# A change to a kernel

A Trainium2 kernel in Tile for eight cores. Each change is traced through the code before it is run; then its result is given, and at the end why.

## The inputs

From the reference program:

~~~python
D_MODEL = 1024
BATCH = 1
SEQ = 2048
DEPTH = 1
CHUNK = 64
D_MIX = D_MODEL
D_LRU = D_MIX // 2
D_ATTN = D_MIX - D_LRU
HEAD_DIM = 64
N_ATTN_HEADS = D_ATTN // HEAD_DIM
LRU_BLOCKS = 8
LRU_BLOCK_W = D_LRU // LRU_BLOCKS
CONV_W = 4
LRU_C = 8.0
Q_BLOCK = 128
N_IN = 2 * D_LRU + 4 * D_ATTN + N_ATTN_HEADS
DEEPNORM_ALPHA = (2.0 * DEPTH) ** 0.25
DEEPNORM_BETA = (8.0 * DEPTH) ** -0.25
LN_EPS = 1e-5
NEG_INF = -1e30
kernel_name = "hymba_rglru_fox_adaln_deepnorm"
_first_inputs = setup_float32
_narrow_inputs = setup_float32
~~~

The reference program's inputs, by name, type and shape, before any split over the cores:

~~~text
x: bfloat16 [1, 2048, 1024]
c: bfloat16 [1, 1024]
w_ada: bfloat16 [1, 1024, 3072]
b_ada: bfloat16 [1, 3072]
w_in: bfloat16 [1, 1024, 3080]
b_fgate: bfloat16 [1, 8]
conv_w: bfloat16 [1, 4, 512]
conv_b: bfloat16 [1, 512]
w_gate_a: bfloat16 [1, 8, 64, 64]
b_gate_a: bfloat16 [1, 512]
w_gate_x: bfloat16 [1, 8, 64, 64]
b_gate_x: bfloat16 [1, 512]
lru_lambda: bfloat16 [1, 512]
norm_lru: bfloat16 [1, 512]
norm_attn: bfloat16 [1, 512]
w_out: bfloat16 [1, 1024, 1024]
ln_gain: bfloat16 [1, 1024]
ln_bias: bfloat16 [1, 1024]
~~~

## The kernel

This version passes the check below.

~~~python
import contextlib
import math
from concourse import mybir, bass
from concourse.libnrt import PhysicalAddress, get_dma_mask_from_physical, logical_to_physical_core_id
AF = mybir.ActivationFunctionType
OP = mybir.AluOpType
AX = mybir.AxisListType
ET = mybir.EngineType
ALL = ("core_a", "core_b", "hbm")
NEG = -1e30
ALPHA = 2.0 ** 0.25
EPS = 1e-5
def input_shard_spec():
    return {
        "x": (None, ALL, None),
        "w_ada": (None, None, ALL),
        "b_ada": (None, ALL),
        "conv_w": (None, None, ALL),
        "conv_b": (None, ALL),
        "w_gate_a": (None, ALL, None, None),
        "b_gate_a": (None, ALL),
        "w_gate_x": (None, ALL, None, None),
        "b_gate_x": (None, ALL),
        "lru_lambda": (None, ALL),
        "norm_lru": (None, ALL),
        "norm_attn": (None, ALL),
    }
def kernel(tc, ins, outs):
    nc = tc.nc
    bf = mybir.dt.bfloat16
    f32 = mybir.dt.float32
    out = outs[0]
    G = [list(range(8))]
    V, S, P, T = nc.vector, nc.scalar, nc.gpsimd, nc.tensor
    with (
        tc.sbuf_pool(name="big", bufs=1) as big,
        tc.sbuf_pool(name="work", bufs=2) as work,
        tc.psum_pool(name="ps", bufs=2) as ps,
    ):
        every = [big.tile([128, 8, 8, 64], bf, name=f"every{j}") for j in range(4)]
        modall = big.tile([128, 8, 3], f32, name="modall")
        lfc = big.tile([128, 8, 2], f32, name="lfc")
        rml = big.tile([128, 8, 66], f32, name="rml")
        rma = [big.tile([64, 8, 128], bf, name=f"rma{t}") for t in range(2)]
        rsa = [big.tile([128, 8, 1], f32, name=f"rsa{t}") for t in range(2)]
        gath = [big.tile([128, 8, 1024], bf, name=f"gath{t}") for t in range(2)]
        def build(cc, order):
            s_ev, s_mod, s_lf, s_l, s_a, s_s, s_g = (
                cc.sems[0:4], cc.sems[4], cc.sems[5], cc.sems[6], cc.sems[7:9], cc.sems[9:11], cc.sems[11:16])
            def bcast(dst, src, sem, **kw):
                inc = cc.remote_dma_broadcast_einops(dst, src, remote_sem=sem, **kw)
                cc.wait_inc(sem, inc, acquire=[dst])
            S.preload_act_table_set("silu_and_others")
            cst = big.tile([8, 128], bf, name="cst")
            nc.sync.dma_start(out=cst[:], in_=ins["c"][0].rearrange("(k p) -> k p", k=8))
            xt = [big.tile([128, 1024], bf, name=f"xt{t}") for t in range(2)]
            nc.sync.dma_start(out=xt[0][:], in_=ins["x"][0, 0:128, :])
            wada = work.tile([128, 8, 384], bf, name="wada", tag="E", bufs=1)
            nc.sync.dma_start(out=wada[:], in_=ins["w_ada"][0].rearrange("(k p) n -> p k n", k=8))
            badas = big.tile([1, 384], bf, name="badas")
            nc.sync.dma_start(out=badas[:], in_=ins["b_ada"][:, :])
            nc.sync.dma_start(out=xt[1][:], in_=ins["x"][0, 128:256, :])
            pid = nc.sync.partition_id()
            wr = [big.tile([128, 8, 2, 64], bf, name=f"wr{m}") for m in range(3)]
            def load_w(m):
                for g in range(2):
                    src = ins["w_in"][0, :, bass.ds(pid * 64 + 512 * (2 * m + g), 64)]
                    nc.sync.dma_start(out=wr[m][:, :, g, :], in_=src.rearrange("(k p) f -> p k f", k=8))
            load_w(1)
            load_w(0)
            ident = big.tile([128, 128], bf, name="ident")
            P.memset(ident[:], 0.0)
            P.affine_select(out=ident[:], in_=ident[:], compare_op=OP.not_equal, fill=1.0, base=0,
                            pattern=[[-1, 128]], channel_multiplier=1)
            mhalf = big.tile([128, 8], f32, name="mhalf")
            P.memset(mhalf[:], -0.5)
            warm = big.tile([128, 512], bf, name="warm")
            V.memset(warm[:], 0.5)
            onesb = big.tile([128, 128], bf, name="onesb")
            V.memset(onesb[:], 1.0)
            onesf = big.tile([128, 128], f32, name="onesf")
            V.memset(onesf[:], 1.0)
            tiny = big.tile([128, 1], f32, name="tiny")
            V.memset(tiny[:], 1e-37)
            lnh = big.tile([128, 1], f32, name="lnh")
            V.memset(lnh[:], math.log(0.5))
            eps = big.tile([128, 1], f32, name="eps")
            V.memset(eps[:], EPS)
            zerob = big.tile([128, 128], bf, name="zerob")
            V.memset(zerob[:], 0.0)
            bones = big.tile([128, 2], bf, name="bones")
            V.memset(bones[:], 0.0)
            V.memset(bones[0:64, 0:1], 1.0)
            V.memset(bones[64:128, 1:2], 1.0)
            mones = big.tile([3, 128], bf, name="mones")
            V.memset(mones[:], -1.0)
            identf = big.tile([128, 128], f32, name="identf")
            P.tensor_copy(identf[:], ident[:])
            wf = big.tile([128, 8, 8], bf, name="wf")
            def keep_warm(n):
                pw = ps.tile([128, 2, 512], f32, name="pw", tag="w")
                for i in range(n):
                    T.matmul(pw[:, i % 2, :], onesb[:], warm[:], start=True, stop=True)
            cact = work.tile([8, 128], bf, name="cact")
            S.activation(cact[:], cst[:], AF.Silu)
            pc = ps.tile([128, 512], f32, name="pc", tag="pv")
            T.transpose(pc[:, 0:4].bitcast(bf), cact[:], ident[0:8, 0:8])
            cT = big.tile([128, 8], bf, name="cT")
            V.tensor_copy(cT[:], pc[:, 0:4].bitcast(bf))
            keep_warm(2)
            rs_, ag_ = [], []
            def ln_stats(t):
                st = work.tile([128, 2, 6], f32, name="st")
                for hh in range(2):
                    V.bn_stats(st[:, hh, :], xt[t][:, 512 * hh:512 * hh + 512])
                ag = work.tile([128, 2], f32, name="ag")
                V.bn_aggr(ag[:], st[:].rearrange("p a b -> p (a b)"))
                ve = work.tile([128, 1], f32, name="ve")
                V.tensor_scalar(ve[:], ag[:, 1:2], EPS, None, OP.add)
                rs = work.tile([128, 1], f32, name="rs")
                P.tensor_tensor(rs[:], ve[:], mhalf[:, 0:1], OP.pow)
                rs_.append(rs)
                ag_.append(ag)
            mine = [big.tile([128, 2, 8, 64], bf, name=f"mine{t}") for t in range(2)]
            def ln_apply(t):
                return ln_flip(ln_norm(t))
            def ln_norm(t):
                xh = work.tile([128, 1024], bf, name="xh", tag="xh", bufs=3)
                V.tensor_scalar(xh[:], xt[t][:], ag_[t][:, 0:1], rs_[t][:], OP.subtract, OP.mult)
                return xh
            def ln_flip(xh):
                pTs = []
                for kh in range(2):
                    pT = ps.tile([128, 2, 512], f32, name="pT", tag="w")[:, 0, :]
                    pTb = pT[:, 0:256].bitcast(bf).rearrange("p (k t) -> p k t", k=4)
                    for k in range(4):
                        kt = 4 * kh + k
                        T.transpose(pTb[:, k, :], xh[:, 128 * kt:128 * kt + 128], ident[:])
                    pTs.append(pTb.rearrange("p k (j t) -> p j k t", j=2))
                return pTs
            def ln_evac(t, pTs):
                V.tensor_copy(mine[t][:, :, 0:4, :], pTs[0])
                S.copy(mine[t][:, :, 4:8, :], pTs[1])
            def gather(t):
                for j in range(2):
                    bcast(every[2 * t + j][:], mine[t][:, j], s_ev[2 * t + j], repeat="R p k t -> S p R k t")
            ln_stats(0)
            pT0 = ln_apply(0)
            pm = ps.tile([128, 512], f32, name="pm", tag="pv")
            for i in range(3):
                for k in range(8):
                    T.matmul(pm[:, i:i + 1], wada[:, k, 128 * i:128 * i + 128], cT[:, k:k + 1],
                             start=(k == 0), stop=False)
                T.matmul(pm[:, i:i + 1], badas[:, 128 * i:128 * i + 128], onesb[0:1, 0:1],
                         start=False, stop=True)
            modc = big.tile([128, 3], f32, name="modc")
            V.tensor_copy(modc[:], pm[:, 0:3])
            keep_warm(8)
            bcast(modall[:], modc[:], s_mod, repeat="R p f -> S p R f")
            mod = modall[:].rearrange("p r i -> p (r i)")
            ln_evac(0, pT0)
            gather(0)
            P.memset(wf[:, 0, 0:1], 0.0)
            P.memset(wr[2][:, 0, 0, 0:1], 0.0)
            nc.sync.dma_start(out=wf[:], in_=ins["w_in"][0, :, 3072:3080].rearrange("(k p) f -> p k f", k=8))
            load_w(2)
            ln_stats(1)
            scl = big.tile([128, 8], f32, name="scl")
            V.tensor_scalar(scl[:], mod[:, 8:16], 1.0, None, OP.add)
            shb = big.tile([128, 8], bf, name="shb")
            V.tensor_copy(shb[:], mod[:, 0:8])
            wm = [big.tile([128, 8, 128], bf, name=f"wm{m}") for m in range(3)]
            bcol = big.tile([128, 3], f32, name="bcol")
            def modulate(m):
                for k in range(8):
                    V.tensor_scalar(wm[m][:, k, :], wr[m][:, k].rearrange("p g f -> p (g f)"), scl[:, k:k + 1], None,
                                    OP.mult)
            def wbias(m):
                pb = ps.tile([128, 512], f32, name="pb", tag="pv")
                for k in range(8):
                    T.matmul(pb[:, 0:1], wr[m][:, k].rearrange("p g f -> p (g f)"),
                             shb[:, k:k + 1], start=(k == 0), stop=(k == 7))
                V.tensor_copy(bcol[:, m:m + 1], pb[:, 0:1])
            qa = big.tile([128, 2048], bf, name="qa")
            ka = big.tile([128, 2048], bf, name="ka")
            xrB = big.tile([128, 1027], bf, name="xrB")
            sz = big.tile([128, 1024], bf, name="sz")
            vza = big.tile([128, 2048], bf, name="vza")
            def tok(ap, j):
                return ap.rearrange("p (r j t) -> p r j t", j=4, t=64)[:, :, j, :]
            def inproj_steps(j, m):
                pj = ps.tile([128, 512], f32, name="pj", **(dict(tag="s") if m < 2 else dict(tag="pv")))
                for k in range(8):
                    T.matmul(pj[:], wm[m][:, k, :], every[j][:, :, k, :], start=(k == 0), stop=(k == 7))
                    if k % 2 and k < 7:
                        yield
                pv3 = pj[:].rearrange("p (r t) -> p r t", r=8)
                if m == 0:
                    for h in range(2):
                        sl = slice(64 * h, 64 * h + 64)
                        V.tensor_scalar(tok(xrB[sl, 3:1027], j), pv3[0:64, 4 * h:4 * h + 4, :], bcol[0:64, 0:1], None,
                                        OP.add)
                    for h in range(2):
                        sl = slice(64 * h, 64 * h + 64)
                        S.activation(tok(sz[sl, :], j), pv3[64:128, 4 * h:4 * h + 4, :], AF.Silu,
                                     bias=bcol[64:128, 0:1])
                elif m == 1:
                    V.tensor_scalar(tok(qa[0:64, :], j), pv3[0:64], bcol[0:64, 1:2], 0.125, OP.add, OP.mult)
                    V.tensor_scalar(tok(ka[0:64, :], j), pv3[64:128], bcol[64:128, 1:2], None, OP.add)
                else:
                    S.activation(tok(vza[0:64, :], j), pv3[0:64], AF.Identity, bias=bcol[0:64, 2:3])
                    S.activation(tok(vza[64:128, :], j), pv3[64:128], AF.Silu, bias=bcol[64:128, 2:3])
            def inproj(j, m):
                for _ in inproj_steps(j, m):
                    pass
            modulate(1)
            wbias(1)
            xh1 = ln_norm(1)
            first = inproj_steps(0, 1)
            for _ in range(3):
                next(first)
            pT1 = ln_flip(xh1)
            ln_evac(1, pT1)
            next(first, None)
            gather(1)
            modulate(0)
            wbias(0)
            inproj(1, 1)
            triU = big.tile([128, 128], f32, name="triU")
            P.affine_select(out=triU[:], in_=onesf[:], compare_op=OP.is_ge, fill=0.0, base=0,
                            pattern=[[1, 128]], channel_multiplier=-1)
            maskqk = big.tile([128, 128], bf, name="maskqk")
            P.affine_select(out=maskqk[:], in_=zerob[:], compare_op=OP.is_ge, fill=NEG, base=0,
                            pattern=[[-1, 128]], channel_multiplier=1)
            maskkq = big.tile([128, 128], bf, name="maskkq")
            P.affine_select(out=maskkq[:], in_=zerob[:], compare_op=OP.is_ge, fill=NEG, base=0,
                            pattern=[[1, 128]], channel_multiplier=-1)
            wga = big.tile([128, 128], bf, name="wga")
            wgx = big.tile([128, 128], bf, name="wgx")
            P.memset(wga[:], 0.0)
            P.memset(wgx[:], 0.0)
            P.memset(qa[64:128, :], 0.0)
            P.memset(ka[64:128, :], 1.0)
            P.memset(xrB[0:64, 0:3], 0.0)
            bfg = big.tile([128, 8], bf, name="bfg")
            nc.sync.dma_start(out=bfg[:], in_=ins["b_fgate"][0].partition_broadcast(128))
            prow = big.tile([10, 2, 64], bf, name="prow")
            nc.sync.dma_start(out=prow[0:4, 0, :], in_=ins["conv_w"][0])
            for i, n in enumerate(["conv_b", "b_gate_a", "b_gate_x", "lru_lambda", "norm_lru", "norm_attn"]):
                nc.sync.dma_start(out=prow[4 + i:5 + i, 0, :], in_=ins[n][:, :])
            for h in range(2):
                sl = slice(64 * h, 64 * h + 64)
                nc.sync.dma_start(out=wga[sl, sl], in_=ins["w_gate_a"][0, 0])
                nc.sync.dma_start(out=wgx[sl, sl], in_=ins["w_gate_x"][0, 0])
            nc.sync.dma_start(out=qa[64:67, :], in_=mones[:].unsqueeze(1).to_broadcast([3, 16, 128]))
            P.tensor_copy(prow[:, 1, :], prow[:, 0, :])
            wfm = big.tile([128, 8, 8], bf, name="wfm")
            V.tensor_tensor(wfm[:], wf[:], scl[:].unsqueeze(2).to_broadcast([128, 8, 8]), OP.mult)
            inproj(0, 0)
            lfo = big.tile([128, 8, 2], f32, name="lfo")
            pf = ps.tile([128, 512], f32, name="pf", tag="pv")
            for k in range(8):
                T.matmul(pf[:, 16:24], shb[:, k:k + 1].to_broadcast([128, 128]), wf[:, k, :],
                         start=(k == 0), stop=(k == 7), skip_group_check=True)
            for t in range(2):
                for j in range(2):
                    for k in range(8):
                        T.matmul(pf[64 * j:64 * j + 64, 8 * t:8 * t + 8], mine[t][:, j, k, :], wfm[:, k, :],
                                 start=(k == 0), stop=(k == 7), skip_group_check=True)
            fz = work.tile([128, 2, 8], f32, name="fz")
            bff = work.tile([128, 8], f32, name="bff")
            V.tensor_tensor(bff[:], pf[:, 16:24], bfg[:], OP.add)
            V.tensor_tensor(fz[:], pf[:, 0:16].rearrange("p (t h) -> p t h", t=2),
                            bff[:].unsqueeze(1).to_broadcast([128, 2, 8]), OP.add)
            fab = work.tile([128, 2, 8], f32, name="fab")
            V.scalar_tensor_tensor(fab[:], fz[:], -1.0, fz[:], OP.mult, OP.max)
            S.preload_act_table_set("natural_log_exp_and_others")
            S.activation(fab[:], fab[:], AF.Exp, scale=-1.0)
            S.activation(fab[:], fab[:], AF.Ln, bias=1.0)
            V.scalar_tensor_tensor(lfo[:].rearrange("p h t -> p t h"), fz[:], 0.0, fab[:], OP.min, OP.subtract)
            bcast(lfc[:], lfo[:], s_lf, rearrange="R p S t -> S p R t")
            inproj(2, 1)
            pp = ps.tile([128, 512], f32, name="pp", tag="pv")
            T.transpose(pp[:, 0:5].bitcast(bf), prow[:].rearrange("r h c -> r (h c)"), ident[0:10, 0:10])
            pcol = big.tile([128, 10], f32, name="pcol")
            V.tensor_copy(pcol[:], pp[:, 0:5].bitcast(bf))
            cw, cb, lam = pcol[:, 0:4], pcol[:, 4:5], pcol[:, 7:8]
            sp = big.tile([128, 8], f32, name="sp")
            V.scalar_tensor_tensor(sp[:, 0:1], lam, -1.0, lam, OP.mult, OP.max)
            V.tensor_scalar(sp[:, 3:4], lam, -1.0, 0.0, OP.mult, OP.max)
            S.activation(sp[:, 1:2], sp[:, 0:1], AF.Exp, scale=-1.0)
            S.activation(sp[:, 2:3], sp[:, 1:2], AF.Ln, bias=1.0)
            S.preload_act_table_set("silu_and_others")
            inproj(1, 0)
            V.tensor_tensor(sp[:, 4:5], sp[:, 3:4], sp[:, 2:3], OP.add)
            sp4 = big.tile([128, 4], f32, name="sp4")
            V.tensor_scalar(sp4[:, 0:1], sp[:, 4:5], 4.0, None, OP.mult)
            V.tensor_scalar(sp4[:, 1:2], sp[:, 4:5], -4.0, None, OP.mult)
            V.tensor_scalar(sp4[:, 2:3], sp[:, 4:5], -8.0, None, OP.mult)
            hb = big.tile([128, 2], f32, name="hb")
            V.tensor_scalar(hb[:], pcol[:, 5:7], 0.5, None, OP.mult)
            dg = big.tile([128, 4, 128], bf, name="dg")
            for k in range(4):
                V.tensor_scalar(dg[:, k, :], ident[:], cw[:, k:k + 1], None, OP.mult)
            lf2 = lfc[:].rearrange("p r t -> p (r t)")
            cs = work.tile([128, 16], f32, name="cs")
            V.tensor_tensor_scan(cs[:], onesf[:, 0:16], lf2, 0.0, OP.mult, OP.add)
            cx = work.tile([128, 16], f32, name="cx")
            V.tensor_tensor(cx[:], cs[:], lf2, OP.subtract)
            inproj(3, 1)
            pd = ps.tile([128, 512], f32, name="pd", tag="pv")
            T.matmul(pd[:, 0:16], triU[:], lf2, start=True, stop=False)
            T.matmul(pd[:, 0:16], onesf[:], cx[:], start=False, stop=True)
            dd = work.tile([128, 16], f32, name="dd")
            V.tensor_copy(dd[:], pd[:, 0:16])
            d3 = work.tile([128, 3, 16], bf, name="d3")
            V.tensor_copy(d3[:, 0, :], dd[:])
            V.tensor_tensor(dd[:], dd[:], d3[:, 0, :], OP.subtract)
            V.tensor_copy(d3[:, 1, :], dd[:])
            V.tensor_tensor(dd[:], dd[:], d3[:, 1, :], OP.subtract)
            V.tensor_copy(d3[:, 2, :], dd[:])
            inproj(2, 0)
            modulate(2)
            wbias(2)
            pdt = ps.tile([128, 512], f32, name="pdt", tag="pv")
            pdb = pdt[0:48, 0:64].bitcast(bf)
            T.transpose(pdb, d3[:].rearrange("p s c -> p (s c)"), ident[:])
            drow = work.tile([48, 128], bf, name="drow")
            V.tensor_copy(drow[:], pdb)
            for s in range(3):
                nc.sync.dma_start(out=ka[64 + s:65 + s, :], in_=drow[16 * s:16 * s + 16, :])
                nc.sync.dma_start(out=qa[67 + s:68 + s, :], in_=drow[16 * s:16 * s + 16, :])
            inproj(3, 0)
            V.tensor_copy(xrB[64:128, 0:3], xrB[0:64, 1024:1027])
            va = big.tile([128, 16, 128], bf, name="va")
            P.memset(va[:, :, 0:64], 1.0)
            xa = [big.tile([128, 1024], f32, name=f"xa{t}") for t in range(2)]
            for t in range(2):
                P.tensor_scalar(xa[t][:], xt[t][:], ALPHA, None, OP.mult)
            wo = big.tile([128, 8, 1024], bf, name="wo")
            wov = ins["w_out"][0].rearrange("(k p) n -> p k n", k=8)
            nc.sync.dma_start(out=wo[:, 0:4], in_=wov[:, 0:4])
            nc.sync.dma_start(out=wo[:, 4:8], in_=wov[:, 4:8])
            gainb = big.tile([128, 1024], bf, name="gainb")
            biasb = big.tile([128, 1024], bf, name="biasb")
            nc.sync.dma_start(out=gainb[:], in_=ins["ln_gain"][0].partition_broadcast(128))
            nc.sync.dma_start(out=biasb[:], in_=ins["ln_bias"][0].partition_broadcast(128))
            pgt = ps.tile([128, 2, 512], f32, name="pgt", tag="w")
            for k in range(8):
                T.matmul(pgt[:, k // 4, 128 * (k % 4):128 * (k % 4) + 128],
                         mod[:, 16 + k:17 + k].to_broadcast([128, 128]), identf[:], start=True, stop=True)
            gateb = work.tile([128, 1024], bf, name="gateb", bufs=1)
            S.copy(gateb[:], pgt[:].rearrange("p a b -> p (a b)"))
            xc = big.tile([128, 1024], bf, name="xc")
            pcv = ps.tile([128, 2, 512], f32, name="pcv", tag="w")
            for n in range(2):
                for k in range(4):
                    T.matmul(pcv[:, n, :], dg[:, k, :], xrB[:, 512 * n + k:512 * n + k + 512],
                             start=(k == 0), stop=(k == 3))
            S.activation(xc[:], pcv[:].rearrange("p a b -> p (a b)"), AF.Identity, bias=cb)
            msl = big.tile([128, 8, 66], f32, name="msl")
            mslb = msl[:].bitcast(bf)
            msa = [big.tile([128, 8, 128], bf, name=f"msa{t}") for t in range(2)]
            qsa = [big.tile([128, 8, 1], f32, name=f"qsa{t}") for t in range(2)]
            ysq = work.tile([128, 2048], bf, name="ysq", tag="E", bufs=1)
            def sel(ap, t, g, lo):
                return ap.rearrange("p (s t i) -> p s t i", t=2, i=128)[:, 4 * g + lo:4 * g + 4, t, :]
            def rowmax(t, g):
                nm = work.tile([128, 4], bf, name="nm")
                for i in range(4):
                    qt = 8 * g + 2 * i + t
                    nk = 128 * (qt + 1)
                    nch = (nk + 511) // 512
                    nmt = work.tile([128, 4], f32, name="nmt")
                    for ch in range(nch):
                        w = min(512, nk - 512 * ch)
                        sp_ = ps.tile([128, 512], f32, name="s1", tag="s")
                        last = ch == nch - 1
                        T.matmul(sp_[:, 0:w], qa[:, 128 * qt:128 * qt + 128], ka[:, 512 * ch:512 * ch + w],
                                 start=True, stop=not last)
                        if last:
                            T.matmul(sp_[:, w - 128:w], ident[:], maskqk[:], start=False, stop=True)
                        V.tensor_reduce(nmt[:, ch:ch + 1], sp_[:, 0:w], axis=AX.X, op=OP.max, negate=True)
                        if last:
                            V.tensor_reduce(nm[:, i:i + 1], nmt[:, 0:nch], axis=AX.X, op=OP.min)
                        yield
                pmr = ps.tile([128, 512], f32, name="pmr", tag="s")
                for i in range(4):
                    T.matmul(pmr[96:97, 128 * i:128 * i + 128], nm[:, i:i + 1], ident[:], start=True, stop=True)
                S.copy(sel(qa[96:97, :], t, g, 0), pmr[96:97, :].rearrange("p (s i) -> p s i", s=4))
            def key_pairs(t, g):
                kmax = 8 * g + 6 + t
                kt = 0
                while kt <= kmax:
                    lo = max(0, (kt - t - 8 * g + 1) // 2)
                    pair = [kt]
                    if kt + 1 <= kmax and max(0, (kt + 2 - t - 8 * g) // 2) == lo:
                        pair.append(kt + 1)
                    yield t, g, pair, lo, kmax
                    kt += len(pair)
            def scores(t, g, pair, lo, kmax):
                n = 128 * (4 - lo)
                st2 = ps.tile([128, 2, 512], f32, name="st2", tag="w")
                for a, k in enumerate(pair):
                    diag = k >= 8 * g + t and (k - t) % 2 == 0
                    T.matmul(st2[:, a, 0:n], ka[:, 128 * k:128 * k + 128], sel(qa[:], t, g, lo),
                             start=True, stop=not diag)
                    if diag:
                        T.matmul(st2[:, a, 0:128], ident[:], maskkq[:], start=False, stop=True)
                pt = work.tile([128, 2, 512], bf, name="pt", bufs=4)
                S.activation(pt[:, 0:len(pair), 0:n], st2[:, 0:len(pair), 0:n], AF.Exp)
                return pt
            pvas = {}
            def values(t, g, pair, lo, kmax, pt):
                n = 128 * (4 - lo)
                if pair[0] == 0:
                    pvas[t, g] = ps.tile([128, 512], f32, name="pva", tag="pv")
                pva = pvas[t, g]
                for a, k in enumerate(pair):
                    T.matmul(pva[:, 512 - n:512], va[:, k, :], pt[:, a, 0:n], start=(k == 0), stop=(k == kmax),
                             skip_group_check=True)
                return pair[-1] == kmax
            def epilogue(t, g):
                pva = pvas[t, g]
                final = (t, g) == (1, 1)
                rc = work.tile([128, 512], f32, name="rc", bufs=1)
                S.activation(rc[64:128, :], pva[0:64, :], AF.Ln)
                S.activation(rc[64:128, :], rc[64:128, :], AF.Exp, scale=-1.0)
                ya = work.tile([128, 512], bf, name="ya")
                V.tensor_tensor(ya[64:128, :], pva[64:128, :], rc[64:128, :], OP.mult)
                yv = ya[64:128, :].rearrange("p (s i) -> p s i", s=4)
                if final:
                    S.activation(sel(ysq[64:128, :], t, g, 0), yv, AF.Square)
                else:
                    V.tensor_tensor(sel(ysq[64:128, :], t, g, 0), yv, yv, OP.mult)
                V.tensor_tensor(msa[t][64:128, 4 * g:4 * g + 4, :], yv, sel(vza[64:128, :], t, g, 0), OP.mult)
            def steps(f, n):
                for _ in range(n):
                    next(f, None)
            def rest(f):
                for _ in f:
                    pass
            def sumsq(dst, lo, ts):
                pss = ps.tile([128, 512], f32, name="pss", tag="s")
                for c, t in enumerate(ts):
                    for s in range(8):
                        T.matmul(pss[:, 8 * c + s:8 * c + s + 1],
                                 ysq[lo:lo + 64, 256 * s + 128 * t:256 * s + 128 * t + 128],
                                 onesb[lo:lo + 64, 0:1], start=True, stop=True)
                V.tensor_copy(dst, pss[:, 0:8 * len(ts)].rearrange("p (c s) -> p s c", s=8))
            def exchange_lru():
                sumsq(msl[:, :, 64:66], 0, (0, 1))
                bcast(rml[:], msl[:], s_l, rearrange="R p S f -> S p R f")
            def exchange(t):
                bcast(rma[t][:], msa[t][64:128], s_a[t], rearrange="R p S f -> S p R f")
                sumsq(qsa[t][:], 64, (t,))
                bcast(rsa[t][:], qsa[t][:], s_s[t], rearrange="R p S f -> S p R f")
            def gating():
                for k in range(8):
                    P.tensor_tensor(wo[:, k, :], wo[:, k, :], gateb[:], OP.mult)
                    yield
            def pairs(dst, src):
                sv = src.rearrange("p (a h) f -> p a h f", h=2)
                for h in range(2):
                    V.tensor_copy(dst[64 * h:64 * h + 64], sv[:, :, h, :])
            def early(t):
                yl = work.tile([128, 4, 128], bf, name="yl", bufs=1)
                pairs(yl, rml[64 * t:64 * t + 64].bitcast(bf)[:, :, 0:128])
                r1 = work.tile([128, 1], f32, name="r1")
                V.tensor_reduce(r1[:], rml[:, :, 64 + t:65 + t].rearrange("p r c -> p c r"), axis=AX.X, op=OP.add)
                S.activation(r1[:], r1[:], AF.Ln, scale=1.0 / 512, bias=eps[:])
                S.activation(r1[:], r1[:], AF.Exp, scale=-0.5)
                yield
                for n in range(2):
                    sl = slice(512 * n, 512 * n + 512)
                    pq = ps.tile([128, 512], f32, name="pq", tag="s")
                    for k in range(4):
                        T.matmul(pq[:], yl[:, k, :], wo[:, k, sl], start=(k == 0), stop=(k == 3))
                    V.scalar_tensor_tensor(xa[t][:, sl], pq[:], r1[:], xa[t][:, sl], OP.mult, OP.add)
                    yield
            def late(t, yo):
                yp = work.tile([128, 4, 128], bf, name="yp", bufs=1)
                pairs(yp, rma[t][:])
                ss = work.tile([128, 2], f32, name="ss")
                V.tensor_reduce(ss[:, 0:1], rsa[t][:].rearrange("p r c -> p c r"), axis=AX.X, op=OP.add)
                gg = work.tile([128, 2], f32, name="gg")
                S.activation(gg[:, 0:1], ss[:, 0:1], AF.Ln, scale=1.0 / 512, bias=eps[:])
                S.activation(gg[:, 0:1], gg[:, 0:1], AF.Exp, scale=0.5)
                V.tensor_scalar(ss[:, 1:2], ss[:, 0:1], EPS / 512, EPS * EPS, OP.mult, OP.add)
                po = [ps.tile([128, 512], f32, name=f"po{n}", tag="s") for n in range(2)]
                for n in range(2):
                    T.matmul(po[n][:], onesb[:], warm[:], start=True, stop=True)
                yield
                S.activation(po[0][:], xa[t][:, 0:512], AF.Identity, scale=gg[:, 0:1])
                V.tensor_scalar(po[1][:], xa[t][:, 512:1024], gg[:, 0:1], None, OP.mult)
                yield
                st = work.tile([128, 2, 6], f32, name="st3")
                for n in range(2):
                    sl = slice(512 * n, 512 * n + 512)
                    for k in range(4):
                        T.matmul(po[n][:], yp[:, k, :], wo[:, 4 + k, sl], start=False, stop=(k == 3),
                                 skip_group_check=True)
                    V.bn_stats(st[:, n, :], po[n][:])
                    yield
                ag = work.tile([128, 2], f32, name="ag3")
                V.bn_aggr(ag[:], st[:].rearrange("p a b -> p (a b)"))
                rs = work.tile([128, 1], f32, name="rs3")
                S.activation(rs[:], ag[:, 1:2], AF.Ln, bias=ss[:, 1:2])
                S.activation(rs[:], rs[:], AF.Exp, scale=-0.5)
                nmr = work.tile([128, 1], f32, name="nmr")
                V.scalar_tensor_tensor(nmr[:], ag[:, 0:1], -1.0, rs[:], OP.mult, OP.mult)
                xn = work.tile([128, 1024], bf, name="xn", tag="xh", bufs=3)
                S.activation(xn[:, 0:512], po[0][:], AF.Identity, scale=rs[:], bias=nmr[:])
                V.tensor_scalar(xn[:, 512:1024], po[1][:], ag[:, 0:1], rs[:], OP.subtract, OP.mult)
                for q in range(4):
                    sl = slice(256 * q, 256 * q + 256)
                    V.tensor_tensor(xn[:, sl], xn[:, sl], gainb[:, sl], OP.mult)
                    V.tensor_tensor(yo[:, sl], xn[:, sl], biasb[:, sl], OP.add)
            def collect(t, yo, cols, sems):
                for arm in tc.SwitchCoreId([ET.Pool, ET.SP], n=128):
                    lr = arm.logical % 8
                    base = arm.logical - lr
                    ph = [logical_to_physical_core_id(base + r, arm.node_id_4, trn_type="TRN2") for r in range(8)]
                    masks = [get_dma_mask_from_physical(p, ph[0]) for p in ph]
                    pa = PhysicalAddress.from_phys(ph[0])
                    ov = out[0].rearrange("(r t p) d -> t p r d", t=2, p=128)[t]
                    for c, sem in zip(cols, sems):
                        cc.remote_dma(gath[t][:, lr, c], yo[:, c], remote_sem=sem, pid=pa.pnc, routing_id=pa.rid,
                                      dma_engine_mask=masks[lr])
                        if lr == 0:
                            cc.wait_inc(sem, sum(bin(m).count("1") for m in masks), acquire=[gath[t][:, :, c]])
                            nc.sync.dma_start(out=ov[:, :, c], in_=gath[t][:, :, c])
            order.close()
            order.enter_context(tc.manual_schedule(engines={ET.PE, ET.Activation, ET.Pool, ET.SP}))
            rm00, rm01, rm10, rm11 = rowmax(0, 0), rowmax(0, 1), rowmax(1, 0), rowmax(1, 1)
            for _ in inproj_steps(0, 2):
                steps(rm00, 1)
            steps(rm00, 1)
            tg = []
            for gi, wg in enumerate((wga, wgx)):
                pg = ps.tile([128, 2, 512], f32, name="pg", tag="w")
                for n in range(2):
                    T.matmul(pg[:, n, :], wg[:], xc[:, 512 * n:512 * n + 512], start=True, stop=True)
                if gi == 0:
                    tt = work.tile([128, 1024], f32, name="tr", tag="L", bufs=3)
                else:
                    tt = work.tile([128, 1024], bf, name="ti", tag="xh", bufs=3)
                S.activation(tt[:], pg[:].rearrange("p a b -> p (a b)"), AF.Tanh, bias=hb[:, gi:gi + 1], scale=0.5)
                tg.append(tt)
                steps(rm00, 1)
            th = big.tile([128, 1024], bf, name="th")
            for _ in inproj_steps(1, 2):
                steps(rm01, 1)
            rest(rm00)
            S.activation(th[:], tg[0][:], AF.Tanh, scale=sp4[:, 0:1], bias=sp4[:, 0:1])
            for _ in inproj_steps(2, 2):
                steps(rm01, 1)
            steps(rm01, 2)
            for _ in inproj_steps(3, 2):
                steps(rm01, 1)
            steps(rm01, 1)
            S.preload_act_table_set("natural_log_exp_and_others")
            a2 = big.tile([128, 1024], bf, name="a2")
            la = work.tile([128, 1024], f32, name="la", tag="L", bufs=3)
            lm = work.tile([128, 1024], f32, name="lm", tag="L", bufs=3)
            hs = big.tile([128, 1024], bf, name="hs")
            hini = work.tile([128, 1], f32, name="hini")
            def vtrans():
                for hv in range(2):
                    pvt = ps.tile([128, 512], f32, name="pvt", tag="pv")
                    pvb = pvt[:].bitcast(bf)[:, 0:512].rearrange("p (c f) -> p c f", c=8)
                    for c in range(8):
                        T.transpose(pvb[:, c, :], vza[0:64, 1024 * hv + 128 * c:1024 * hv + 128 * c + 128],
                                    ident[0:64, 0:64])
                    V.tensor_copy(va[:, 8 * hv:8 * hv + 8, 64:128], pvb)
                V.tensor_scalar(vza[64:128, :], vza[64:128, :], pcol[64:128, 9:10], None, OP.mult)
            def lru():
                S.activation(a2[:], tg[0][:], AF.Exp, scale=sp4[:, 2:3], bias=sp4[:, 2:3])
                P.tensor_tensor(tg[1][:], tg[1][:], xc[:], OP.mult)
                P.tensor_tensor(tg[1][:], tg[1][:], xc[:], OP.add)
                V.tensor_scalar(a2[:], a2[:], 1.0, None, OP.add)
                V.tensor_tensor(a2[:], a2[:], th[:], OP.mult)
                yield
                S.activation(la[:], tg[0][:], AF.Exp, scale=sp4[:, 1:2], bias=sp4[:, 1:2])
                V.tensor_scalar(sz[:], sz[:], pcol[:, 8:9], None, OP.mult)
                yield
                S.activation(lm[:], a2[:], AF.Ln, bias=tiny[:])
                yield
                S.activation(a2[:], lm[:], AF.Exp, scale=0.5, bias=lnh[:])
                V.tensor_tensor(a2[:], a2[:], tg[1][:], OP.mult)
                yield
                V.tensor_tensor_scan(hs[0:64, :], la[0:64, :], a2[0:64, :], 0.0, OP.mult, OP.add)
                V.tensor_copy(hini[64:128, :], hs[0:64, 1023:1024])
                P.tensor_tensor(ysq[0:64, 0:1024], hs[0:64, :], hs[0:64, :], OP.mult)
                yield
                V.tensor_tensor_scan(hs[64:128, :], la[64:128, :], a2[64:128, :], hini[64:128, :], OP.mult, OP.add)
                P.tensor_tensor(ysq[0:64, 1024:2048], hs[64:128, :], hs[64:128, :], OP.mult)
                yield
                for h in range(2):
                    sl = slice(64 * h, 64 * h + 64)
                    for t in range(2):
                        hv = hs[sl, :].rearrange("p (s t i) -> p s t i", t=2, i=128)[:, :, t, :]
                        zv = sz[sl, :].rearrange("p (s t i) -> p s t i", t=2, i=128)[:, :, t, :]
                        V.tensor_tensor(mslb[64 * t:64 * t + 64, 4 * h:4 * h + 4, 0:128], hv, zv, OP.mult)
                    yield
            L = lru()
            yo = [work.tile([128, 1024], bf, name=f"yo{t}", bufs=1) for t in range(2)]
            C = gating()
            E0, E1, L0, L1 = early(0), early(1), late(0, yo[0]), late(1, yo[1])
            stream = [p for tg_ in ((0, 0), (0, 1), (1, 0), (1, 1)) for p in key_pairs(*tg_)]
            fill = {
                0: [(rm01, 2)], 1: [(L, 1), (rm01, 20), (rm10, 1)], 2: [(rm10, 2)], 3: [(L, 1), (rm10, 2)],
                4: [(rm10, 1), (C, 3)], 5: [(L, 1), (rm10, 20), (rm11, 1)], 6: [(L, 1), (rm11, 2)],
                7: [(rm11, 2), (C, 1)],
                8: [(rm11, 2), (C, 1)], 9: [(rm11, 2), (C, 1)], 10: [(rm11, 2), (C, 1)], 11: [(rm11, 2), (C, 1)],
                12: [(rm11, 20), (L, 1)], 13: [(L, 1)], 14: [(L, 1)], 15: [(L, 1)],
                18: [(E0, 2)], 19: [(E0, 2), (L0, 1)], 20: [(L0, 1)], 21: [(L0, 1)], 22: [(L0, 1)],
                23: [(L0, 2)],
            }
            queue = []
            def drain_one():
                p, pt = queue.pop(0)
                if values(*p, pt):
                    epilogue(p[0], p[1])
            for i, p in enumerate(stream):
                queue.append((p, scores(*p)))
                if i == 1:
                    vtrans()
                if len(queue) > 2:
                    drain_one()
                if i == 16:
                    exchange_lru()
                    exchange(0)
                for f, n in fill.get(i, []):
                    steps(f, n)
            drain_one()
            steps(E1, 2)
            drain_one()
            steps(E1, 2)
            collect(0, yo[0], [slice(0, 1024)], s_g[0:1])
            keep_warm(4)
            exchange(1)
            keep_warm(7)
            rest(L1)
            collect(1, yo[1], [slice(256 * c, 256 * c + 256) for c in range(4)], s_g[1:5])
        shared = [e[:] for e in every] + [modall[:], lfc[:]] + [rml[:]] + [r[:] for r in rma + rsa] + [g[:] for g in gath]
        with tc.collective(replica_groups=G, shared_outs=shared, sems=16) as cc:
            with contextlib.ExitStack() as order:
                order.enter_context(tc.manual_schedule(engines={ET.PE, ET.Activation, ET.DVE, ET.Pool, ET.SP}))
                build(cc, order)
~~~

## The check

Each version is built for the chip and then run in the instruction-level simulator with its race detector on. The run must end, and the outputs must be finite and agree with the reference within bounds. A version can fail by a data race, a semaphore race, a deadlock, NaN or inf, wrong values, a read of memory that it has not written, or a refusal by the build. The simulator fills memory that was never written with NaN and refuses most reads of bytes that still belong to an earlier tile. Tile gives a tile its slot at its first write; tiles of one tag take their slots in the order in which the code first writes them, while other ready work may be reordered; a deadlock over slots is found when the kernel is built.

## Change 1, to the kernel above

~~~diff
--- before.py
+++ after.py
@@ -46,7 +46,7 @@
         gath = [big.tile([128, 8, 1024], bf, name=f"gath{t}") for t in range(2)]
         def build(cc, order):
             s_ev, s_mod, s_lf, s_l, s_a, s_s, s_g = (
-                cc.sems[0:4], cc.sems[4], cc.sems[5], cc.sems[6], cc.sems[7:9], cc.sems[9:11], cc.sems[11:16])
+                cc.sems[0:4], cc.sems[4], cc.sems[5], cc.sems[6], cc.sems[7:9], cc.sems[9:11], cc.sems[11:19])
             def bcast(dst, src, sem, **kw):
                 inc = cc.remote_dma_broadcast_einops(dst, src, remote_sem=sem, **kw)
                 cc.wait_inc(sem, inc, acquire=[dst])
@@ -440,8 +440,8 @@
             def rest(f):
                 for _ in f:
                     pass
-            def sumsq(dst, lo, ts):
-                pss = ps.tile([128, 512], f32, name="pss", tag="s")
+            def sumsq(dst, lo, ts, tag="s"):
+                pss = ps.tile([128, 512], f32, name="pss", tag=tag)
                 for c, t in enumerate(ts):
                     for s in range(8):
                         T.matmul(pss[:, 8 * c + s:8 * c + s + 1],
@@ -453,7 +453,7 @@
                 bcast(rml[:], msl[:], s_l, rearrange="R p S f -> S p R f")
             def exchange(t):
                 bcast(rma[t][:], msa[t][64:128], s_a[t], rearrange="R p S f -> S p R f")
-                sumsq(qsa[t][:], 64, (t,))
+                sumsq(qsa[t][:], 64, (t,), "s" if t == 0 else "pv")
                 bcast(rsa[t][:], qsa[t][:], s_s[t], rearrange="R p S f -> S p R f")
             def gating():
                 for k in range(8):
@@ -614,8 +614,7 @@
                 7: [(rm11, 2), (C, 1)],
                 8: [(rm11, 2), (C, 1)], 9: [(rm11, 2), (C, 1)], 10: [(rm11, 2), (C, 1)], 11: [(rm11, 2), (C, 1)],
                 12: [(rm11, 20), (L, 1)], 13: [(L, 1)], 14: [(L, 1)], 15: [(L, 1)],
-                18: [(E0, 2)], 19: [(E0, 2), (L0, 1)], 20: [(L0, 1)], 21: [(L0, 1)], 22: [(L0, 1)],
-                23: [(L0, 2)],
+                17: [(E0, 1)], 19: [(E0, 1)], 20: [(E0, 1), (E1, 1)], 21: [(E1, 1)], 22: [(E1, 1), (L0, 1)], 23: [(L0, 1)],
             }
             queue = []
             def drain_one():
@@ -633,18 +632,18 @@
                     exchange(0)
                 for f, n in fill.get(i, []):
                     steps(f, n)
+            quarters = [slice(256 * c, 256 * c + 256) for c in range(4)]
             drain_one()
-            steps(E1, 2)
             drain_one()
-            steps(E1, 2)
-            collect(0, yo[0], [slice(0, 1024)], s_g[0:1])
-            keep_warm(4)
+            steps(L0, 2)
             exchange(1)
-            keep_warm(7)
+            rest(L0)
+            collect(0, yo[0], quarters, s_g[0:4])
+            keep_warm(9)
             rest(L1)
-            collect(1, yo[1], [slice(256 * c, 256 * c + 256) for c in range(4)], s_g[1:5])
+            collect(1, yo[1], quarters, s_g[4:8])
         shared = [e[:] for e in every] + [modall[:], lfc[:]] + [rml[:]] + [r[:] for r in rma + rsa] + [g[:] for g in gath]
-        with tc.collective(replica_groups=G, shared_outs=shared, sems=16) as cc:
+        with tc.collective(replica_groups=G, shared_outs=shared, sems=19) as cc:
             with contextlib.ExitStack() as order:
                 order.enter_context(tc.manual_schedule(engines={ET.PE, ET.Activation, ET.DVE, ET.Pool, ET.SP}))
                 build(cc, order)
~~~

### Trace

1. Hunks in order.
 - `s_g` becomes `cc.sems[11:19]`, eight semaphores where there were five.
 - `sumsq` gains a `tag` argument that selects the PSUM tag of `pss`.
 - `exchange(t)` passes "s" for t=0 and "pv" for t=1.
 - `fill` moves E0 to 17/19/20, puts E1 at 20/21/22 and L0 at 22/23.
 - The tail becomes: two drains, `steps(L0, 2)`, `exchange(1)`, `rest(L0)`, `collect(0)` in quarters on `s_g[0:4]`, `keep_warm(9)`, `rest(L1)`, `collect(1)` on `s_g[4:8]`.
 - `sems=16` becomes 19.

2. Semaphores. Slices 0:4, 4, 5, 6, 7:9, 9:11 and 11:19 cover 0..18, so 19 names are needed and 19 are requested. `collect(0)` takes indices 11..14 and `collect(1)` takes 15..18. The `zip(cols, sems)` pairs four with four both times, so each quarter has its own semaphore and nothing is shared. The Trainium skill gives 256 hardware semaphores per core. How many the collective helper may hand out is not printed.

3. Stream length, by running `key_pairs`.
 - (0,0), kmax 6: [0],[1,2],[3,4],[5,6], indices 0..3.
 - (0,1), kmax 14: [0,1],[2,3],[4,5],[6,7],[8],[9,10],[11,12],[13,14], indices 4..11.
 - (1,0), kmax 7: four pairs, 12..15.
 - (1,1), kmax 15: eight pairs, 16..23.

 Every fill index up to 23 therefore exists. An item is drained two trips later, so the epilogues run at i=5, 13, 17 and in the second drain after the loop.

4. Are the generators advanced far enough? `early` has three yields: the setup, n=0 and n=1. E0 gets three steps (17, 19, 20), which issue both halves. E1 gets three (20, 21, 22), also both halves. `late` yields after the warm matmuls, after the seeding, and after each n. L0 step 1 is at 22 and step 2 at 23; `steps(L0, 2)` gives n=0 and n=1, and `rest(L0)` finishes with `yo`. L1 runs entirely in `rest(L1)`. No half is dropped.

5. Inputs of the moved early work. E0 at 17 reads `rml`, whose `bcast` with its `wait_inc(... acquire=[dst])` is traced at i=16, before the fill. L's eight yields are consumed at 1, 3, 5, 6, 12, 13, 14, 15, so `msl` and the lower half of `ysq` have all their writers traced before 16. `gating` takes 3+5=8 steps by i=11, so `wo` is fully scaled. E1 reads the other half of `rml`, from the same exchange, and `xa[1]`, written before the loop. It needs nothing from `exchange(1)`.

6. Could `yl` with `bufs=1` block? At i=20 E0's third step traces its last reads of `yl`, and only then does E1 write its own `yl`. The PE matmuls that release the slot stand earlier in PE's fixed order and wait for nothing of E1. `r1` has two slots, one each.

7. PSUM tag "s", two slots. The order of first writes is E0 n0 (19), E0 n1 (20), E1 n0 (21), E1 n1 (22), then `po0`, `po1` of L0 (22). Each `pq` is released by its `V.scalar_tensor_tensor`, whose inputs are ready independently of later tiles. After 22, `po0` and `po1` hold both slots until the `xn` reads in `rest(L0)`. Does anything ask for "s" in between? E1's last `pq` precedes L0 at i=22; the row maxima ended at i=12; `keep_warm` uses "w"; `values` uses "pv". The remaining candidate is `pss` in `exchange(1)`, traced before `rest(L0)`. With "s" it would sit on PE ahead of nothing that frees a slot: the `xn` reads are ACT and DVE work depending on matmuls already issued, so even that would only be a delay. It takes "pv" anyway.

8. Tag "pv" for `pss`. The last two tiles there are `pva` of (1,0) and of (1,1). The first is read by the epilogue at i=17, by the Ln and the `ya` multiply, and is then free. `pss` takes that slot while (1,1) uses the other. No reader of (1,0) stands after `pss`, since `pvas[1, 0]` is not used again. The shape is the same one-bank [128, 512] tile.

9. Contents of `pss`. Its eight single-column matmuls read `ysq[64:128]` for t=1. Columns s=0..3 come from epilogue (1,0), and s=4..7 from epilogue (1,1), the ACT Square, traced in the second drain ahead of `exchange(1)`. Each matmul has `start=True`; the skill says that clears bits and not data, and no later matmul accumulates, so all eight columns survive. The copy takes columns 0..7 into `qsa[1]`, [128,8,1].

10. Accumulators over the longer wait. The warm matmuls with `start=True` set the written bits over all 512 columns of each `po`. ACT and DVE then overwrite the values, and the skill states that such writes neither set nor clear bits. The later `start=False` matmuls thus add onto the seed. A clear could only come from a `start=True` matmul or a transpose in the same bank, and step 7 shows no other tile in these banks from 22 to `rest(L0)`. The seed at 23 reads `xa[0]` after E0's updates, traced at 19 and 20.

11. Cross-core order. Each core sends `msa[1]`, then waits for `rma[1]`, then sends `qsa[1]` and waits for `rsa[1]`, and only then reaches `collect(0)`. Can a wait hold back another core's send? `msa[1]` and `qsa[1]` depend on local attention only. L0's remainder depends on `rma[0]` and `rsa[0]`, exchanged at 16. All eight cores issue the sends in the same order, each before its own wait, and core 0's gather wait comes after its exchanges. No cycle forms, whichever engine carries the waits.

12. Quartered `collect(0)`. Each source sends `yo[:, c]` into its own `gath[0][:, lr, c]`, disjoint by core and quarter. Core 0 waits for the sum of the mask bits on that quarter's semaphore, acquires `gath[t][:, :, c]`, and then issues the output DMA of exactly those columns. `yo[0]` is written in the same 256-column quarters by `rest(L0)`, traced before.

13. Reuse by L1. `yp` has one slot, and L0's matmuls reading it precede L1's write. The `xh` tag has three slots for the two `xn` and `ti`; `ti` ended with L's fourth step. L1's `po` tiles take the slots that L0's `xn` reads release. There is no new SBUF tile.

14. Weighing. No fault was followed to a failure. The riskiest new access is L0's pair of `po` tiles staying live across `exchange(1)`; the line `sumsq(qsa[t][:], 64, (t,), "s" if t == 0 else "pv")` keeps `pss` out of their banks. The residual doubt is a builder limit on 19 collective semaphores, which no printed line shows. The forecast is a pass.

Verdict before the run: it passes the check (chance of passing: 86 in 100).

### Result

The version passed the check.

## Why change 1 passed

A near version deadlocked:

~~~text
concourse.bass_interp.DeadlockException: Deadlock detected!
Tile pq_1206 (needed by I-1207, InstMatmult from kernel.py::478) is waiting for a slot of tag 's' of pool 'ps' (bufs=2); all of that tag's slots are held by po0_1194, po1_1195.
If the tiles on a line above must be live at the same time, raise bufs= for their tag or give some of them another tag.
Core 0, ins I-1208, InstMatmult from kernel.py::478 deadlocked waiting for instruction I-1207, InstMatmult from kernel.py::478 to start in instruction I-1208
Core 0, ins I-1209, InstMatmult from kernel.py::478 deadlocked waiting for instruction I-1208, InstMatmult from kernel.py::478 to start in instruction I-1209
[cut]
~~~

From that version to this one:

~~~diff
--- before.py
+++ after.py
@@ -615,5 +615,5 @@
                 8: [(rm11, 2), (C, 1)], 9: [(rm11, 2), (C, 1)], 10: [(rm11, 2), (C, 1)], 11: [(rm11, 2), (C, 1)],
                 12: [(rm11, 20), (L, 1)], 13: [(L, 1)], 14: [(L, 1)], 15: [(L, 1)],
-                17: [(E0, 1)], 19: [(E0, 1)], 20: [(E0, 1), (E1, 1)], 21: [(E1, 1), (L0, 1)], 22: [(E1, 1), (L0, 1)],
+                17: [(E0, 1)], 19: [(E0, 1)], 20: [(E0, 1), (E1, 1)], 21: [(E1, 1)], 22: [(E1, 1), (L0, 1)], 23: [(L0, 1)],
             }
             queue = []
~~~

The place most easily broken is tag "s" of pool `ps` (`bufs=2`). One step of `late` takes both slots at once: `po = [ps.tile([128, 512], f32, name=f"po{n}", tag="s") for n in range(2)]`, first written by the warm matmuls. They are freed only after the `xn` reads, which need later matmuls into `po`. PE keeps code order under `manual_schedule`. So a `pq` of `early` that falls between L0's first step and those matmuls can never get a slot.

The line that prevents this is `21: [(E1, 1)], 22: [(E1, 1), (L0, 1)], 23: [(L0, 1)]`. E1's steps at 20, 21 and 22 are the setup, n=0 and n=1. The last `pq` is therefore written before `po0` and `po1`, and its release needs only `V.scalar_tensor_tensor`. The remaining L0 matmuls come in `steps(L0, 2)`, with no `pq` between.

The near version had `(L0, 1)` at 21 too. There `po0` and `po1` took the slots before E1's n=1 `pq` at 22. The message says so: `pq_1206` waits while the slots "are held by po0_1194, po1_1195". The slot rule comes from the check's description and the message, the order from the code.

On a chip. No chip run of this version is shown, and a pass in the simulator leaves that open.

The trace in hindsight. The forecast was right. Step 7 decided it: it lists E1's n=1 `pq` at 22 before `po0`, `po1`, and says "E1's last `pq` precedes L0 at i=22".

Step 14 names a different riskiest access, L0's `po` pair live across `exchange(1)`, and rests it on the tag of `pss`, though step 7 had already called a `pss` under "s" only a delay; that delay is not run.

Step 11 is false in "only then reaches `collect(0)`": by default `cc.wait_inc` executes nothing and holds no engine. Later accesses to `rma[1]` and `rsa[1]` wait, and `collect(0)` touches neither. Its conclusion of no cycle stands.

Step 2's open doubt, resting on the unprinted helper limit, is settled: 19 semaphores were accepted. The recounted stream, eight `lru` yields and eight gating steps agree. Step 5 is false in one detail: not all writers of `msl` are traced before 16, since `sumsq` in `exchange_lru` writes its columns 64:66 at i=16. That write stands ahead of the `bcast` of `msl`, so the step's conclusion holds.

To carry over. When generator steps that take PSUM tiles are moved in a fixed PE order, list the first writes per tag. No further tile of a tag may fall between tiles that fill all that tag's slots and the later matmuls those tiles need before release.
